# A change to a kernel

A Trainium2 kernel in Tile for eight cores. Each change is traced through the code before it is run; then its result is given, and at the end why.

## The inputs

From the reference program:

~~~python
D_MODEL = 1024
BATCH = 1
SEQ = 256
DEPTH = 1
CHUNK = 64
Q_BLOCK = 128
POOL_WINDOWS = (2, 4, 8, 16)
N_POOL_GROUPS = len(POOL_WINDOWS)
POOL_WIDTH = D_MODEL // 2
POOL_GROUP = POOL_WIDTH // N_POOL_GROUPS
N_HEADS = 4
HEAD_DIM = D_MODEL // 16
V_HEAD_DIM = 2 * HEAD_DIM
QK_WIDTH = N_HEADS * 2 * HEAD_DIM
ATTN_WIDTH = N_HEADS * V_HEAD_DIM
ROT_DIM = HEAD_DIM // 4
ROPE_THETA = 500000.0
N_BRANCHES = 2
IN_WIDTH = POOL_WIDTH + 2 * QK_WIDTH + ATTN_WIDTH + N_BRANCHES * D_MODEL
N_EXPERTS = 32
TOP_K = 4
D_EXPERT = D_MODEL
SWIGLU_LIMIT = 7.0
SWIGLU_ALPHA = 1.702
NORM_EPS = 1e-6
kernel_name = "hybrid_pool_diffattn_moe_block"
_drawn_inputs = setup_float32
def setup_float32(seed: int = 0) -> dict:
    key = jax.random.key(0)
    ks = jax.random.split(key, 26)
    f32 = jnp.float32
    nrm = lambda k, shape, sc: jax.random.normal(k, shape, f32) * sc
    L, D, E, F = DEPTH, D_MODEL, N_EXPERTS, D_EXPERT
    return {
        "x": nrm(ks[0], (BATCH, SEQ, D), 1.0),
        "mix_norm_g": 1.0 + nrm(ks[1], (L, D), 0.05),
        "w_in": nrm(ks[2], (L, D, IN_WIDTH), D ** -0.5),
        "b_branch_gate": nrm(ks[3], (L, N_BRANCHES * D), 0.02),
        "pool_w": nrm(ks[4], (L, N_POOL_GROUPS, POOL_GROUP, POOL_GROUP), POOL_GROUP ** -0.5),
        "pool_scale": 1.0 + nrm(ks[5], (L, POOL_WIDTH), 0.1),
        "pool_up": nrm(ks[6], (L, POOL_WIDTH, D), POOL_WIDTH ** -0.5),
        "q_norm_g": 1.0 + nrm(ks[7], (L, HEAD_DIM), 0.05),
        "k_norm_g": 1.0 + nrm(ks[8], (L, HEAD_DIM), 0.05),
        "lambda_q1": nrm(ks[9], (L, HEAD_DIM), 0.1),
        "lambda_k1": nrm(ks[10], (L, HEAD_DIM), 0.1),
        "lambda_q2": nrm(ks[11], (L, HEAD_DIM), 0.1),
        "lambda_k2": nrm(ks[12], (L, HEAD_DIM), 0.1),
        "subln_g": 1.0 + nrm(ks[13], (L, V_HEAD_DIM), 0.05),
        "attn_up": nrm(ks[14], (L, ATTN_WIDTH, D), ATTN_WIDTH ** -0.5),
        "w_out": nrm(ks[15], (L, D, D), D ** -0.5),
        "ffn_norm_g": 1.0 + nrm(ks[16], (L, D), 0.05),
        "router_w": nrm(ks[17], (L, D, E), D ** -0.5),
        "router_b": nrm(ks[18], (L, E), 0.01),
        "exp_w_gate": nrm(ks[19], (L, E, D, F), D ** -0.5),
        "exp_b_gate": nrm(ks[20], (L, E, F), 0.02),
        "exp_w_up": nrm(ks[21], (L, E, D, F), D ** -0.5),
        "exp_b_up": nrm(ks[22], (L, E, F), 0.02),
        "exp_w_down": nrm(ks[23], (L, E, F, D), F ** -0.5),
        "exp_b_down": nrm(ks[24], (L, E, D), 0.02),
    }
def setup_float32(seed=0):
    import zlib
    import numpy as np
    out = dict(_drawn_inputs(seed))
    spreads = {}
    factors = {'b_branch_gate': 3.16,
     'lambda_k1': 5.419,
     'exp_b_gate': 7.054,
     'exp_b_up': 8.0,
     'exp_b_down': 6.691}
    for name, (base, spread) in spreads.items():
        noise = np.random.default_rng([zlib.crc32(name.encode()), seed]).standard_normal(out[name].shape)
        drawn = base * np.exp(spread * noise) if base else spread * noise
        out[name] = __import__('jax').numpy.asarray(drawn.astype(out[name].dtype))
    for name, factor in factors.items():
        out[name] = (out[name] * factor).astype(out[name].dtype)
    return out
def setup_inputs():
    return {k: jnp.asarray(v).astype(jnp.bfloat16) for k, v in setup_float32(0).items()}
~~~

## The kernel

This version passes the check below. Parts that the changes do not touch are left out, as marked.

~~~python
import numpy as np
import ml_dtypes
import concourse.bass as bass
from concourse import mybir
from concourse.kernels.custom_comms.operand import get_peer_info
from concourse.libnrt import PhysicalAddress, logical_to_physical_core_id
BF = mybir.dt.bfloat16
F32 = mybir.dt.float32
ALU = mybir.AluOpType
ACTF = mybir.ActivationFunctionType
AX = mybir.AxisListType
ALL8 = ("core_a", "core_b", "hbm")
NE = 4
CAP = 64
ARMS = 512
THR = 64
EPS = 1e-6
DEPTH = 1 << 20
EARLY = 3 << 18
SHALLOW = ()
BLOCKS = ((0, 512), (512, 768), (768, 1024))
def input_shard_spec():
    return {
        "w_out": (None, ALL8[:2], None),
        "pool_up": (None, None, ALL8[:2]),
        "attn_up": (None, None, ALL8[:2]),
        "exp_w_gate": (None, ALL8, None, None),
        "exp_b_gate": (None, ALL8, None),
        "exp_w_up": (None, ALL8, None, None),
        "exp_b_up": (None, ALL8, None),
        "exp_w_down": (None, ALL8, None, None),
        "exp_b_down": (None, ALL8, None),
    }
# ... lines 34 to 78 left out
def kernel(tc, ins, outs):
# ... lines 80 to 88 left out
    with ExitStack() as st:
        cp = st.enter_context(tc.sbuf_pool(name="const", bufs=1))
# ... lines 91 to 93 left out
        def bank(i, shape, dt=F32, name="pb"):
            return pp.tile(shape, dt, name=f"{name}", tag=f"bank{i}")
        every = rp.tile([128, 8, 128], BF, name="every")
        big = rp.tile([128, 2048], BF, name="big")
        rs1 = rp.tile([128, 2, 1024], BF, name="rs1")
        H2 = rp.tile([128, 4, 2, 256], BF, name="H2")
        comb4 = rp.tile([128, 2, 4], F32, name="comb4")
# ... lines 101 to 104 left out
        rs2 += [rp.tile([128, 2, hi - lo], BF, name=f"rs2_{lo}")[:] for lo, hi in blocks[1:]]
        outg += [rp.tile([128, (hi - lo) // 128, 256], BF, name=f"outg_{lo}")[:] for lo, hi in blocks[1:]]
# ... lines 107 to 131 left out
        ones = cp.tile([128, 128], BF, name="ones")
        nc.vector.memset(ones[:], 1.0)
        half_c = cp.tile([128, 8], F32, name="half_c")
        nc.vector.memset(half_c[:], -0.5)
        epsc = cp.tile([128, 1], F32, name="epsc")
        nc.vector.memset(epsc[:], EPS)
        tl = cp.tile([128, 1], F32, name="tl")
        nc.scalar.activation(tl[:], epsc[:], ACTF.Sqrt)
        xt = cp.tile([128, 2, 1024], BF, name="xt", tag="A4", bufs=1)
        xr = ins["x"][0].rearrange("(h p) d -> p h d", p=128)
        nc.sync.dma_start(out=xt[:, 0, :], in_=xr[:, 0, :])
        comf = cp.tile([128, 144], F32, name="comf")
# ... lines 144 to 146 left out
        rows = cp.tile([28, 128], BF, name="rows")
# ... lines 148 to 150 left out
        rw = cp.tile([128, 4, 2, 32], BF, name="rw")
        nc.scalar.dma_start(out=rw[:].rearrange("p c j e -> p c (j e)"),
                          in_=ins["router_w"][0].rearrange("(c i j) e -> i c (j e)", c=4, j=2))
        rowg = cp.tile([3, 64], BF, name="rowg")
        rowb = cp.tile([8, 128], BF, name="rowb")
        nc.vector.memset(rowb[:], 0.0)
        ident = com[:, 0:128]
        onesf = cp.tile([128, 128], F32, name="onesf")
        nc.vector.memset(onesf[:], 1.0)
        ebias = cp.tile([128, 2, NE, 128], BF, name="ebias")
        bd = cp.tile([128, 1024], BF, name="bd")
# ... lines 162 to 164 left out
        wx = cp.tile([128, 8, 256], BF, name="wx", tag="q4", bufs=3)
        nc.sync.dma_start(out=wx[:], in_=w_in[:, :, bass.ds((pid % 4) * 512 + (pid // 4) * 256, 256)])
        core = cp.tile([128, 352], BF, name="core")
        nc.sync.dma_start(out=core[:], in_=t_core[bass.ds(pid, 1), :, :].rearrange("o p f -> p (o f)"))
        wg = cp.tile([128, 8, 256], BF, name="wg", tag="q4", bufs=3)
        nc.sync.dma_start(out=wg[:], in_=w_in[:, :, bass.ds((pid % 2) * 1024 + (pid // 2) * 256 + 2048, 256)])
        cf = comf[:, 96:144]
        msk = cp.tile([4, 512], BF, name="msk")
# ... lines 173 to 179 left out
        pw = cp.tile([128, 128], BF, name="pw")
        nc.sync.dma_start(out=pw[:], in_=ins["pool_w"][0, bass.ds(pid // 2, 1)].rearrange("o c d -> c (o d)"))
        up = cp.tile([128, 4, 256], BF, name="up")
# ... lines 183 to 187 left out
        wo = cp.tile([128, 2, 1024], BF, name="wo", tag="q4", bufs=3)
        nc.sync.dma_start(out=wo[:], in_=ins["w_out"][0].rearrange("(k p) d -> p k d", p=128))
        hG = [wp.tile([128, 1, 1024], BF, name=f"hG{i}", tag=f"hG{i}", bufs=1) for i in range(2)]
# ... lines 191 to 194 left out
        def load(key, shape, src):
            t = wp.tile(shape, BF, name="w_%s_%d_%d_%d" % key, tag="w", bufs=54)
            d = nc.sync.dma_start(out=t[:], in_=src)
            dmas.append((d.ins, shape[1] * shape[2] * 256))
            total = 0
            for prev, size in reversed(dmas):
                total += size
                if total > (EARLY if len(dmas) in SHALLOW else DEPTH):
                    tc.add_manual_dep(d.ins, prev.name, mybir.DependencyInfo(
                        mybir.DependencyClass.Sync, mybir.DependencyReason.DATA), reason="weight queue depth")
                    break
            wtiles[key] = t
# ... lines 207 to 223 left out
        def wdown(e, f, lo):
            if e < NE - 1:
                return wtiles["d", e, f, 0][:, 0, :], 0
            return wlast[lo, f], lo
        def after(d, e):
            tc.add_manual_dep(d.ins, e.ins.name, mybir.DependencyInfo(
                mybir.DependencyClass.NoSync, mybir.DependencyReason.DATA), reason="order")
            return d
        def after_h(d):
            return after(d, hd)
        def warm(n, d, b=7):
            pd = bank(b, [128, 256], name="pd")
            for _ in range(n):
                last = nc.tensor.matmul(pd[:], ones[:], core[:, 0:256], start=True, stop=True)
                if d is not None:
                    after(last, d)
            return last
# ... lines 241 to 243 left out
        junk = cp.tile([128, 1024], BF, name="junk")
        ss1 = cp.tile([128, 2], F32, name="ss1")
        r1 = cp.tile([128, 2], F32, name="r1")
        def rsqrt_of(dst, ss, n, scale):
            nc.vector.tensor_scalar(dst, ss, scale, EPS, ALU.mult, ALU.add)
            return nc.gpsimd.tensor_tensor(dst, dst, half_c[0:dst.shape[0], 0:n], ALU.pow)
        colsT = cp.tile([128, 11], F32, name="colsT")
        gm1 = cp.tile([128, 8], F32, name="gm1")
# ... lines 252 to 254 left out
        half_f = cp.tile([128, 8], F32, name="half_f")
        nc.vector.tensor_copy(half_f[:, 0:2], core[:, 256:258])
        nc.vector.tensor_copy(half_f[:, 2:8], core[:, 269:275])
        hT = [cp.tile([128, 2, 256], BF, name=f"hT{i}", tag=f"hx{i}", bufs=1) for i in range(4)]
# ... lines 259 to 264 left out
        s3 = cp.tile([3, 128], BF, name="s3")
# ... lines 266 to 271 left out
        cm = cp.tile([128, 2, 24], F32, name="cm")
# ... lines 273 to 277 left out
        G = cp.tile([128, 2, 4, 64], F32, name="G", tag="t2", bufs=5)
        SN = cp.tile([128, 2, 4, 16], F32, name="SN")
# ... lines 280 to 292 left out
        r1q = cp.tile([128, 2], F32, name="r1q")
        nc.vector.tensor_tensor(r1q[:], r1[:], r1[:], ALU.mult)
        nc.vector.tensor_scalar(r1q[:], r1q[:], 1.0 / 64, None, ALU.mult)
        diag = cp.tile([128, 2, 128], F32, name="diag", tag="diag", bufs=1)
        for h in range(2):
            nc.vector.tensor_scalar(diag[:, h, :], ident, r1[:, h:h + 1], None, ALU.mult)
        r1x = cp.tile([128, 2, 2], F32, name="r1x")
# ... lines 300 to 303 left out
        for i, src in enumerate((hT, hG)):
            for a in range(8):
                for h in range(2):
                    ht = nc.tensor.matmul(prj[:, h, :], src[a // 2][:, a % 2, 128 * h:128 * h + 128], wx[:, a, :],
                                          start=i + a + h == 0, stop=i == 1 and a == 7, skip_group_check=True)
        isel = cp.tile([128, 2, 128], BF, name="isel")
        for h in range(2):
            nc.vector.tensor_scalar(isel[:, h, :], ident, half_f[:, h:h + 1], None, ALU.mult)
        uind = cp.tile([4, 128], BF, name="uind")
        after_h(nc.vector.tensor_scalar(uind[:], msk[:, 0:128], half_f[0:4, 7:8], None, ALU.mult))
        qT = cp.tile([128, 2, 128], BF, name="qT")
        nc.vector.memset(qT[:], 0.0)
        sq = cp.tile([128, 8, 64], F32, name="sq", tag="t2", bufs=5)
        qk4 = prj[:].rearrange("p h (j d) -> p (h j) d", d=64)
        nc.scalar.activation(sq[:], qk4, ACTF.Square)
        ssq = cp.tile([128, 8], F32, name="ssq")
        qn = cp.tile([128, 8, 64], F32, name="qn", tag="t2", bufs=5)
        qr = cp.tile([128, 2, 2, 2, 64], BF, name="qr", tag="qr", bufs=1)
        rt = cp.tile([128, 8, 16], F32, name="rt")
# ... lines 323 to 343 left out
        colsB = cp.tile([128, 8], F32, name="colsB")
# ... lines 345 to 347 left out
        lp = cp.tile([64, 2], F32, name="lp")
# ... lines 349 to 351 left out
        s0 = cp.tile([8, 128], BF, name="s0")
# ... lines 353 to 355 left out
        gsub = cp.tile([128, 128], F32, name="gsub")
        after(nc.scalar.mul(gsub[:], pgs[:], 0.8), sv)
        cnt_i = cp.tile([128, 192], mybir.dt.int32, name="cnt_i", tag="ex0", bufs=1)
        after(nc.gpsimd.iota(cnt_i[:, 0:128], pattern=[[1, 128]], base=0, channel_multiplier=-1), last_row)
        nc.gpsimd.iota(cnt_i[:, 128:192], pattern=[[1, 64]], base=1, channel_multiplier=0)
        Lst = cp.tile([128, 128], BF, name="Lst")
        after(nc.vector.tensor_scalar(Lst[:], cnt_i[:, 0:128], 0.0, None, ALU.is_gt), sv)
        count = cp.tile([128, 64], F32, name="count")
        after(nc.vector.tensor_copy(count[:], cnt_i[:, 128:192]), sv)
        iota = count[:]
        if THR < CAP:
            first = cp.tile([128, 64], F32, name="first")
# ... lines 368 to 370 left out
        le = cp.tile([128, 2], F32, name="le")
        after(nc.scalar.activation(le[:], pls[:], ACTF.Exp), sv)
        lam = cp.tile([128, 1], F32, name="lam")
# ... lines 374 to 376 left out
        rB = cp.tile([128, 256], F32, name="rB", tag="rB", bufs=1)
# ... lines 378 to 387 left out
        kT = cp.tile([128, 256], BF, name="kT")
# ... lines 389 to 400 left out
        pT = cp.tile([128, 128], BF, name="pT")
# ... lines 402 to 404 left out
        mine = cp.tile([128, 2, 128], BF, name="mine")
        nc.scalar.activation(mine[:, 0, :], pyg[:], ACTF.Copy, scale=colsT[:, 10:11])
        mx = cp.tile([128, 2], F32, name="mx")
        nc.vector.reduce_max(mx[:], psc[:], AX.X)
        nmx = cp.tile([128, 2], F32, name="nmx")
        nc.vector.tensor_scalar(nmx[:], mx[:], -0.125, None, ALU.mult)
        ex = cp.tile([128, 2, 256], BF, name="ex", tag="t1", bufs=1)
        sm = cp.tile([128, 2], F32, name="sm")
        eT = cp.tile([128, 2, 256], BF, name="eT", tag="qr", bufs=1)
        po = bank(6, [128, 2, 128], name="po")
        for m in range(2):
            nc.scalar.activation(ex[:, m, :], psc[:, m, :], ACTF.Exp, bias=nmx[:, m:m + 1], scale=0.125,
                                 accum_out=sm[:, m:m + 1])
        for m in range(2):
            peT = bank(m, [128, 256], BF, name=f"peT{m}")
            for h in range(2):
                nc.tensor.transpose(peT[:, 128 * h:128 * h + 128], ex[:, m, 128 * h:128 * h + 128], ident)
            nc.vector.tensor_copy(eT[:, m, :], peT[:])
            for h in range(2):
                for i, r in enumerate((3,)):
                    pm = nc.tensor.matmul(po[:, m, :], eT[:, m, 128 * h:128 * h + 128], rcv[:, r, h, :], start=h == 0, stop=h == 1)
        warm(9, pm, 5)
        rs = cp.tile([128, 2], F32, name="rs")
        nc.vector.reciprocal(rs[:], sm[:])
        nc.vector.tensor_tensor(rs[:, 1:2], rs[:, 1:2], lam[:], ALU.mult)
        o1 = cp.tile([128, 128], F32, name="o1")
        nc.vector.tensor_scalar(o1[:], po[:, 0, :], rs[:, 0:1], None, ALU.mult)
        nc.vector.scalar_tensor_tensor(o1[:], po[:, 1, :], rs[:, 1:2], o1[:], ALU.mult, ALU.add)
        so = cp.tile([128, 1], F32, name="so")
        nc.scalar.activation(junk[:, 0:128], o1[:], ACTF.Square, accum_out=so[:])
        rsqrt_of(so[:], so[:], 1, 1.0 / 128)
        ob = cp.tile([128, 128], BF, name="ob")
        nc.vector.scalar_tensor_tensor(ob[:], o1[:], so[:], gsub[:], ALU.mult, ALU.mult)
        poT = bank(0, [128, 128], BF, name="poT")
        pot = nc.tensor.transpose(poT[:], ob[:], ident)
        warm(26, pot, 5)
        mo = nc.vector.tensor_copy(mine[:, 1, :], poT[:])
        send(S_O, 8, 4, lambda t: t % 2, lambda me, k: [(mine[:, k], every[:, me])])
        rb = cp.tile([1, 32], BF, name="rb")
        after(nc.gpsimd.dma_start(out=rb[:], in_=ins["router_b"][:, :]), pow1)
        g2r = cp.tile([4, 256], BF, name="g2r")
        after(nc.gpsimd.dma_start(out=g2r[:], in_=ins["ffn_norm_g"][0].rearrange("(c f) -> c f", c=4)), pow1)
        after(nc.gpsimd.dma_start(out=ebias[0:8, 0], in_=ins["exp_b_gate"][0].rearrange("e (a p) -> a e p", p=128)), pow1)
        after(nc.gpsimd.dma_start(out=ebias[0:8, 1], in_=ins["exp_b_up"][0].rearrange("e (a p) -> a e p", p=128)), pow1)
        after(nc.gpsimd.dma_start(out=bd[0:NE, :], in_=ins["exp_b_down"][0]), pow1)
        blk = cp.tile([128, 8, 64], BF, name="blk")
        nc.vector.tensor_copy(blk[:], ident[:, 0:8].unsqueeze(2).to_broadcast([128, 8, 64]))
        pg = bank(7, [128, 2, 256], name="pg")
        for s in range(2):
            for i, src in enumerate((hT, hG)):
                for a in range(8):
                    after(nc.tensor.matmul(pg[:, s, :], wg[:, a, 128 * s:128 * s + 128], src[a // 2][:, a % 2, :],
                                           start=i + a == 0, stop=i == 1 and a == 7), ht)
        th = cp.tile([128, 2, 256], F32, name="th", tag="t2", bufs=5)
        after(nc.vector.tensor_tensor(th[:], pg[:], rB[:].unsqueeze(1).to_broadcast([128, 2, 256]), ALU.mult), sv)
        for s in range(2):
            nc.scalar.activation(th[:, s, :], th[:, s, :], ACTF.Tanh, bias=colsT[:, 8 + s:9 + s], scale=0.5)
        px2 = bank(0, [128, 256], name="px2")
        def own_rows(src, first):
            for q in range(4):
                for h in range(2):
                    lhs = core[:, 288 + 32 * h:320 + 32 * h] if first else com[:, 128 + 32 * h:160 + 32 * h]
                    d = nc.tensor.matmul(px2[32 * q:32 * q + 32, :], lhs, src[:, h, 256 * q:256 * q + 256],
                                         start=first and h == 0, stop=not first and h == 1, skip_group_check=True)
            return d
        pre = own_rows(xt, True)
        pg2 = bank(1, [128, 256], name="pg2")
        pre = after(nc.tensor.matmul(pg2[:], msk[:, 384:512], g2r[:], start=True, stop=True), pre)
        g2b = cp.tile([128, 256], F32, name="g2b", tag="diag", bufs=1)
        after(nc.scalar.copy(g2b[:], pg2[:]), mo)
        sumq = cp.tile([128, 4, 32], F32, name="sumq")
        nc.vector.reduce_sum(sumq[:, 0, :], ident.rearrange("p (j m) -> p m j", j=4), AX.X)
        for j in range(1, 4):
            nc.vector.tensor_copy(sumq[:, j, :], sumq[:, 0, :])
        cc.wait_inc(S_O, 32, acquire=[every[:]])
        ev = every[:].rearrange("p r f -> p (r f)")
        mT = cp.tile([128, 2, 256], BF, name="mT")
        for k in range(2):
            py = bank(3 - k, [128, 256], name=f"py{k}")
            for g in range(4):
                after(nc.tensor.matmul(py[:], up[:, g, 128 * k:128 * k + 128], ev[:, 256 * g:256 * g + 256],
                                       start=g == 0, stop=g == 3), pre)
            nc.vector.scalar_tensor_tensor(mT[:, k, :], th[:, k, :], 1.0, py[:], ALU.add, ALU.mult)
        part = cp.tile([128, 2, 1024], BF, name="part", tag="B4", bufs=1)
        pxs = [bank(4 + i, [128, 512], name=f"px{i}") for i in range(4)]
        for k in range(2):
            for i in range(4):
                h, n = divmod(i, 2)
                nc.tensor.matmul(pxs[i][:], mT[:, k, 128 * h:128 * h + 128], wo[:, k, 512 * n:512 * n + 512],
                                 start=k == 0, stop=k == 1)
        for i in range(4):
            h, n = divmod(i, 2)
            if n == 0:
                nc.vector.tensor_scalar(part[:, h, 512 * n:512 * n + 512], pxs[i][:], 0.5, None, ALU.mult)
            else:
                nc.scalar.mul(part[:, h, 512 * n:512 * n + 512], pxs[i][:], 0.5)
        cc.remote_dma_broadcast_einops(rs1[:], part[:], remote_sem=S_R1, rearrange="R (S p) h c -> S (R p) h c")
        cc.wait_inc(S_R1, 16, acquire=[rs1[:]])
        own_rows(rs1, False)
        s2 = cp.tile([128, 2], F32, name="s2")
        nc.scalar.activation(junk[:, 0:256], px2[:], ACTF.Square, accum_out=s2[:, 0:1])
        x2 = cp.tile([128, 256], F32, name="x2")
        nc.vector.tensor_copy(x2[:], px2[:])
        ps2 = bank(1, [128, 1], name="ps2")
        nc.tensor.matmul(ps2[:], sumq[:].rearrange("p j m -> p (j m)"), s2[:, 0:1], start=True, stop=True)
        xg = cp.tile([128, 256], F32, name="xg", tag="rB", bufs=1)
        nc.vector.tensor_scalar(s2[:, 1:2], ps2[:], 1.0 / 1024, EPS, ALU.mult, ALU.add)
        nc.gpsimd.tensor_tensor(s2[:, 1:2], s2[:, 1:2], half_c[:, 0:1], ALU.pow)
        nc.vector.tensor_tensor(xg[:], x2[:], g2b[:], ALU.mult)
        h2 = cp.tile([128, 256], BF, name="h2")
        nc.vector.tensor_scalar(h2[:], xg[:], s2[:, 1:2], None, ALU.mult)
        send(S_H, 8, 8, lambda t: 0, lambda me, k: [
            (h2[16 * g:16 * g + 16, :], H2[16 * me:16 * me + 16, g // 2, g % 2, :]) for g in range(8)])
        h2l = cp.tile([128, 256], BF, name="h2l")
        nc.vector.scalar_tensor_tensor(h2l[:], xg[:], s2[:, 1:2], h2[:], ALU.mult, ALU.subtract)
        ph2 = bank(2, [128, 4, 128], BF, name="ph2")
        for j in range(4):
            nc.tensor.transpose(ph2[:, j, :], (h2, h2l)[j // 2][:, j % 2::2], ident)
        h2T = cp.tile([128, 4, 128], BF, name="h2T", tag="t1", bufs=1)
        nc.vector.tensor_copy(h2T[:], ph2[:])
        pl = bank(3, [32, 32], name="pl")
        nc.tensor.matmul(pl[:], ones[0:1, 0:32], rb[:], start=True, stop=False)
        for q in range(4):
            for j in range(4):
                mm = nc.tensor.matmul(pl[:], h2T[:, j, 32 * q:32 * q + 32], rw[:, q, j % 2, :], start=False,
                                      stop=q == 3 and j == 3)
        warm(23, mm)
        lg = cp.tile([32, 32], F32, name="lg")
        nc.vector.tensor_copy(lg[:], pl[:])
        m8 = cp.tile([32, 8], F32, name="m8")
        nc.vector.max(m8[:], lg[:])
        i8 = cp.tile([32, 8], mybir.dt.uint32, name="i8")
        nc.vector.max_index(i8[:], m8[:], lg[:])
        i4 = cp.tile([32, 4], F32, name="i4")
        nc.vector.tensor_scalar(i4[:], i8[:, 0:4], 1.0, None, ALU.add)
        nm = cp.tile([32, 1], F32, name="nm")
        nc.vector.tensor_scalar(nm[:], m8[:, 0:1], -1.0, None, ALU.mult)
        e4 = cp.tile([32, 4], F32, name="e4")
        se = cp.tile([32, 1], F32, name="se")
        nc.scalar.activation(e4[:], m8[:, 0:4], ACTF.Exp, bias=nm[:], accum_out=se[:])
        nc.vector.reciprocal(se[:], se[:])
        oh = cp.tile([32, 4, 32], F32, name="oh")
        nc.vector.tensor_tensor(oh[:], count[0:32, 0:32].unsqueeze(1).to_broadcast([32, 4, 32]),
                                i4[:].unsqueeze(2).to_broadcast([32, 4, 32]), ALU.is_equal)
        nc.vector.tensor_tensor(oh[:], oh[:], e4[:].unsqueeze(2).to_broadcast([32, 4, 32]), ALU.mult)
        cb = cp.tile([32, 32], F32, name="cb")
        nc.vector.reduce_sum(cb[:], oh[:].rearrange("p k e -> p e k"), AX.X)
        nc.vector.tensor_scalar(cb[:], cb[:], se[:], None, ALU.mult)
        cc.remote_dma_broadcast_einops(comb4[:], cb[:], remote_sem=S_C, rearrange="R (h p) (S e) -> S (R p) h e",
                                       sizes={"p": 16, "e": 4})
        cc.wait_inc(S_H, 64, acquire=[H2[:]])
        cc.wait_inc(S_C, 16, acquire=[comb4[:]])
        sel = cp.tile([128, 2, 4], BF, name="sel")
        nc.vector.tensor_scalar(sel[:], comb4[:], 0.0, None, ALU.is_gt)
        ppos = bank(0, [128, 2, 4], name="ppos")
        nc.tensor.matmul(ppos[:, 0, :], Lst[:], sel[:, 0, :], start=True, stop=True)
        nc.tensor.matmul(ppos[:, 1, :], ones[:], sel[:, 0, :], start=True, stop=False)
        nc.tensor.matmul(ppos[:, 1, :], Lst[:], sel[:, 1, :], start=False, stop=True)
        pcnt = bank(3, [128, 4], name="pcnt")
        for h in range(2):
            mm = nc.tensor.matmul(pcnt[:], ones[:], sel[:, h, :], start=h == 0, stop=h == 1)
        mm = warm(3, mm)
        nover = cp.tile([128, 8], F32, name="nover")
        over = cp.tile([128, 4, 4], F32, name="over")
        for k in range(4):
            nc.vector.tensor_scalar(over[:, :, k], pcnt[:], float(THR + CAP * k), None, ALU.is_gt)
        nc.vector.reduce_sum(nover[:, 0:4], over[:], AX.X)
        nc.vector.reduce_sum(nover[:, 4:5], over[:].rearrange("p e k -> p (e k)"), AX.X)
        nover_i = cp.tile([128, 8], mybir.dt.int32, name="nover_i")
        nc.vector.tensor_copy(nover_i[:, 0:5], nover[:, 0:5])
        slot = cp.tile([128, 8], F32, name="slot")
        nc.vector.scalar_tensor_tensor(slot[:], ppos[:].rearrange("p h e -> p (h e)"), 1.0,
                                       sel[:].rearrange("p h e -> p (h e)"), ALU.add, ALU.mult)
        P = cp.tile([128, 2, 4 * CAP], BF, name="P")
        for e in range(NE):
            nc.vector.tensor_tensor(P[:, :, CAP * e:CAP * e + CAP], iota.unsqueeze(1).to_broadcast([128, 2, CAP]),
                                    slot[:].rearrange("p (h e) -> p h e", h=2)[:, :, e:e + 1].to_broadcast([128, 2, CAP]),
                                    ALU.is_equal)
        P8 = P[:].rearrange("p h (e s) -> p (h e) s", e=4)
        cw = cp.tile([128, 8], F32, name="cw")
        nc.vector.tensor_scalar(cw[:], comb4[:].rearrange("p h e -> p (h e)"), 0.5, None, ALU.mult)
        Pw = cp.tile([128, 2, 4 * CAP], BF, name="Pw")
        cpad = cp.tile([128, 2, 128], BF, name="cpad")
        nc.vector.memset(cpad[:], 0.0)
        XT = []
        def gather(e, mm=mm):
            px = bank(2 + e, [128, 8, CAP], name=f"pxt{e}")
            x_ = cp.tile([128, 8, CAP], BF, name=f"XT{e}", tag=f"hx{e}", bufs=1)
            for i in range(2):
                for a in range(4 * i, 4 * i + 4):
                    for h in range(2):
                        after(nc.tensor.matmul(px[:, a, :], H2[:, a // 2, h, 128 * (a % 2):128 * (a % 2) + 128],
                                               P[:, h, CAP * e:CAP * e + CAP], start=h == 0, stop=h == 1), mm)
                if i == 0:
                    nc.vector.tensor_copy(x_[:, 0:4, :], px[:, 0:4, :])
                else:
                    nc.scalar.copy(x_[:, 4:8, :], px[:, 4:8, :])
            XT.append(x_)
        gather(0)
        gather(1)
        halves = {}
        def half_up(e, j, fill=()):
            if e == 1 and j == 1:
                overflow()
            k = ("exp_w_gate", "exp_w_up")[j]
            ps = bank(j, [128, 512], name=f"pgu{e}_{j}")
            seq(nc.tensor.matmul(ps[:], ebias[:, j, e, :], blk[:].rearrange("p f s -> p (f s)"), start=True, stop=False,
                                 skip_group_check=True))
            fill = list(fill)
            for a in range(8):
                if fill:
                    fill.pop(0)()
                w = wtiles[k, e, a, 0][:, 0, :]
                for f in range(8):
                    seq(nc.tensor.matmul(ps[:, 64 * f:64 * f + 64], w[:, 128 * f:128 * f + 128], XT[e][:, a, :],
                                         start=False, stop=a == 7, skip_group_check=True))
            if j == 0:
                g = cp.tile([128, 512], F32, name="ge", tag="q4", bufs=3)
                nc.vector.tensor_scalar(g[:], ps[:], 7.0, None, ALU.min)
                t = cp.tile([128, 512], F32, name="te", tag="t2", bufs=5)
                nc.scalar.activation(t[:], g[:], ACTF.Tanh, scale=0.851)
                nc.vector.scalar_tensor_tensor(t[:], t[:], 1.0, g[:], ALU.add, ALU.mult)
                halves[0] = t
            else:
                a_ = cp.tile([128, 8, CAP], BF, name="ae", tag="ae", bufs=2)
                u = cp.tile([128, 512], F32, name="ue", tag="q4", bufs=3)
                nc.vector.tensor_scalar(u[:], ps[:], 7.0, -7.0, ALU.min, ALU.max)
                nc.vector.scalar_tensor_tensor(a_[:].rearrange("p f s -> p (f s)"), u[:], 1.0, halves[0][:],
                                               ALU.add, ALU.mult)
                halves[2] = a_
                return a_
        last_mm = None
        def seq(d):
            nonlocal last_mm
            if last_mm is not None:
                after(d, last_mm)
            last_mm = d
            return d
        def swiglu(pg_, pu_, dst, n):
            g = cp.tile([n, 512], F32, name="ge", tag="q4", bufs=3)
            nc.vector.tensor_scalar(g[:], pg_, 7.0, None, ALU.min)
            t = cp.tile([n, 512], F32, name="te", tag="q4", bufs=3)
            nc.scalar.activation(t[:], g[:], ACTF.Tanh, scale=0.851)
            u = cp.tile([n, 512], F32, name="ue", tag="q4", bufs=3)
            nc.vector.tensor_scalar(u[:], pu_, 7.0, -7.0, ALU.min, ALU.max)
            nc.vector.scalar_tensor_tensor(t[:], t[:], 1.0, g[:], ALU.add, ALU.mult)
            nc.vector.scalar_tensor_tensor(dst, u[:], 1.0, t[:], ALU.add, ALU.mult)
        part2 = [cp.tile([128, 2, hi - lo], BF, name=f"part2_{lo}", tag=("A4", "hx0", "hx1")[i], bufs=1) for i, (lo, hi) in enumerate(blocks)]
        fin = [cp.tile([128, 256], BF, name=f"fin_{lo}") for lo, hi in blocks]
        orr = out[0].rearrange("(h p) d -> p h d", p=128)
        def overflow():
            total = nc.values_load(nover_i[0:1, 4:5], min_val=0, max_val=16)
            with tc.If(total > 0):
                with tc.For_i(0, NE, 1) as e:
                    rest = cp.tile([128, 2], F32, name="rest")
                    nc.vector.tensor_scalar(rest[:], slot[:].rearrange("p (h e) -> p h e", h=2)[:, :, bass.ds(e, 1)]
                                            .rearrange("p h o -> p (h o)"), float(-THR), None, ALU.add)
                    we = cp.tile([128, 2], F32, name="we")
                    nc.vector.tensor_copy(we[:], cw[:].rearrange("p (h e) -> p h e", h=2)[:, :, bass.ds(e, 1)]
                                          .rearrange("p h o -> p (h o)"))
                    eb = [cp.tile([1, 1024], BF, name=f"eb{j}", tag="t2", bufs=5) for j in range(2)]
                    for j, k in enumerate(("exp_b_gate", "exp_b_up")):
                        nc.gpsimd.dma_start(out=eb[j][:], in_=ins[k][0, bass.ds(e, 1), :])
                    n_e = nc.values_load(nover_i[0:1, bass.ds(e, 1)], min_val=0, max_val=4)
                    with tc.For_i(0, n_e, 1):
                        Po = cp.tile([128, 2, CAP], BF, name="Po")
                        Pwo = cp.tile([128, 2, CAP], BF, name="Pwo")
                        for h in range(2):
                            nc.vector.tensor_scalar(Po[:, h, :], count[:], rest[:, h:h + 1], None, ALU.is_equal)
                            nc.vector.tensor_scalar(Pwo[:, h, :], Po[:, h, :], we[:, h:h + 1], None, ALU.mult)
                        nc.vector.tensor_scalar(rest[:], rest[:], float(-CAP), None, ALU.add)
                        pxo = bank(2, [128, 8, CAP], name="pxo")
                        for a in range(8):
                            for h in range(2):
                                nc.tensor.matmul(pxo[:, a, :], H2[:, a // 2, h, 128 * (a % 2):128 * (a % 2) + 128], Po[:, h, :],
                                                 start=h == 0, stop=h == 1)
                        XO = cp.tile([128, 8, CAP], BF, name="XO", tag="hx0", bufs=1)
                        nc.vector.tensor_copy(XO[:], pxo[:])
                        pto = bank(3, [128, 256], BF, name="pto")
                        for i in range(2):
                            for h in range(2):
                                nc.tensor.transpose(pto[64 * i:64 * i + 64, 128 * h:128 * h + 128], Pwo[:, h, :], ident)
                        PTo = cp.tile([128, 256], BF, name="PTo", tag="qr", bufs=1)
                        nc.vector.tensor_copy(PTo[:], pto[:])
                        def piece(k, q):
                            t = cp.tile([128, 2, 1024], BF, name="wo_piece", tag="A4" if q % 2 == 0 else "B4", bufs=1)
                            nc.gpsimd.dma_start(out=t[:], in_=ins[k][0, bass.ds(e, 1), 256 * q:256 * q + 256, :]
                                                .rearrange("o (a p) f -> p (o a) f", p=128))
                            return t
                        pgu = [bank(2 + j, [128, 512], name=f"pgo{j}") for j in range(2)]
                        for j, k in enumerate(("exp_w_gate", "exp_w_up")):
                            for n in range(2):
                                nc.tensor.matmul(pgu[j][64 * n:64 * n + 64, :], ones[0:1, 0:64],
                                                 eb[j][:, 512 * n:512 * n + 512], start=True, stop=False, skip_group_check=True)
                            for q in range(4):
                                w = piece(k, q)
                                for i in range(2):
                                    for n in range(2):
                                        nc.tensor.matmul(pgu[j][64 * n:64 * n + 64, :], XO[:, 2 * q + i, :],
                                                         w[:, i, 512 * n:512 * n + 512],
                                                         start=False, stop=q == 3 and i == 1, skip_group_check=True)
                        as_ = cp.tile([128, 512], BF, name="as_", tag="t2", bufs=5)
                        swiglu(pgu[0][:], pgu[1][:], as_[:], 128)
                        pao = [bank(2 + n, [128, 4, CAP], BF, name=f"pao{n}") for n in range(2)]
                        for f in range(8):
                            r = 64 * (f // 4)
                            nc.tensor.transpose(pao[f // 4][:, f % 4, :], as_[r:r + 64, 128 * (f % 4):128 * (f % 4) + 128],
                                                ident[r:r + 64, r:r + 64])
                        ao = cp.tile([128, 8, CAP], BF, name="ao", tag="ae", bufs=2)
                        for n in range(2):
                            nc.vector.tensor_copy(ao[:, 4 * n:4 * n + 4, :], pao[n][:])
                        yo_ = bank(3, [128, 512], name="yo_")
                        for q in range(4):
                            w = piece("exp_w_down", q)
                            for n in range(2):
                                for i in range(2):
                                    nc.tensor.matmul(yo_[64 * n:64 * n + 64, :], ao[:, 2 * q + i, :],
                                                     w[:, i, 512 * n:512 * n + 512], start=q == 0 and i == 0,
                                                     stop=q == 3 and i == 1, skip_group_check=True)
                        yo = cp.tile([128, 512], BF, name="yo", tag="t2", bufs=5)
                        nc.vector.tensor_copy(yo[:], yo_[:])
                        for n in range(2):
                            for h in range(2):
                                nc.tensor.matmul(acc[h][n][:], PTo[64 * n:64 * n + 64, 128 * h:128 * h + 128],
                                                 yo[64 * n:64 * n + 64, :], start=False, stop=False,
                                                 skip_group_check=True)
        flip = [0]
        def evac(dst, src):
            flip[0] ^= 1
            if flip[0]:
                nc.vector.tensor_copy(dst, src)
            else:
                nc.scalar.copy(dst, src)
        def tables():
            gather(2)
            gather(3)
            nc.vector.tensor_tensor(Pw[:].rearrange("p h (e s) -> p (h e) s", e=4), P8,
                                    cw[:].unsqueeze(2).to_broadcast([128, 8, CAP]), ALU.mult)
            nc.vector.tensor_copy(cpad[:, :, 0:4], comb4[:])
            pwt = [bank(6 + i, [128, 2, 256], BF, name=f"pwt{i}") for i in range(2)]
            pct = bank(2, [128, 256], BF, name="pct")
            for e in (0, 2, 3):
                for i in range(2):
                    es = i if e == 0 else e
                    for h in range(2):
                        nc.tensor.transpose(pwt[e // 2][64 * i:64 * i + 64, e % 2, 128 * h:128 * h + 128],
                                            Pw[:, h, CAP * es:CAP * es + CAP], ident)
            for h in range(2):
                nc.tensor.transpose(pct[:, 128 * h:128 * h + 128], cpad[:, h, :], ident)
            PwT = cp.tile([128, 4, 256], BF, name="PwT")
            for i in range(2):
                nc.vector.tensor_copy(PwT[:, 2 * i:2 * i + 1 + i, :], pwt[i][:, 0:1 + i])
            combT = cp.tile([128, 256], BF, name="combT")
            nc.scalar.copy(combT[:], pct[:])
            acc = [[bank(4 + 2 * h + n, [128, 512], name=f"acc{h}{n}") for n in range(2)] for h in range(2)]
            for h in range(2):
                for n in range(2):
                    nc.tensor.matmul(acc[h][n][:], combT[:, 128 * h:128 * h + 128], bd[:, 512 * n:512 * n + 512],
                                     start=True, stop=False, skip_group_check=True)
            return PwT, acc
        def down_one(e, acts, between=None):
            yb = [bank(2 + n, [128, 512], name=f"yb{e}{n}") for n in range(2)]
            y = cp.tile([128, 1024], BF, name="y", tag="t2", bufs=5)
            def chunk(n, q):
                lo, hi = 512 * n, 512 * n + 512
                for i in range(2):
                    if e == 1:
                        w = wdown(i, q, lo)[0]
                        seq(nc.tensor.matmul(yb[n][64 * i:64 * i + 64, :], acts[i][:, q, :], w[:, lo:hi],
                                             start=q == 0, stop=q == 7, skip_group_check=True))
                        continue
                    w, off = wdown(e, 2 * q + i, lo)
                    seq(nc.tensor.matmul(yb[n][64 * i:64 * i + 64, :], acts[0][:, 2 * q + i, :], w[:, lo:hi],
                                         start=q == 0, stop=q == 3, skip_group_check=True))
            def done(n):
                evac(y[:, 512 * n:512 * n + 512], yb[n][:])
            nq = 8 if e == 1 else 4
            for q in range(nq):
                chunk(0, q)
            done(0)
            rest = [lambda q=q: chunk(1, q) for q in range(nq)] + [lambda: done(1)]
            if between is not None:
                between(rest)
            else:
                for r in rest:
                    r()
            def spread():
                for n in range(2):
                    for h in range(2):
                        seq(nc.tensor.matmul(acc[h][n][:], PwT[:, e if e > 1 else 0, 128 * h:128 * h + 128],
                                             y[:, 512 * n:512 * n + 512], start=False, stop=False, skip_group_check=True))
            return spread
        def skip():
            pass
        def both(fs):
            return lambda: [f() for f in fs]
        half_up(0, 0)
        act0 = half_up(0, 1)
        PwT, acc = tables()
        half_up(1, 0)
        act1 = half_up(1, 1)
        half_up(2, 0)
        spread = down_one(1, (act0, act1))
        act2 = half_up(2, 1)
        spread()
        half_up(3, 0)
        spread = down_one(2, (act2,), lambda rest: half_up(3, 1, [skip, skip, skip, both(rest[:2]), skip, skip, both(rest[2:4]), rest[4]]))
        act = halves[2]
        spread()
        last_mm = warm(6, last_mm, 3)
        e = NE - 1
        y = cp.tile([128, 1024], BF, name="y", tag="t2", bufs=5)
        free = iter((0, 1, 2, 3))
        quarters = [[(c, bank(next(free), [128, 256], name=f"yl{c}")) for c in range(lo, hi, 256)] for lo, hi in blocks]
        prev = last_mm
        def order(d):
            nonlocal prev
            if prev is not None:
                after(d, prev)
            prev = d
        def down(b, q0, q1):
            lo = blocks[b][0]
            ds = []
            for q in range(q0, q1):
                for c, yq in quarters[b]:
                    for i in range(2):
                        w = wdown(e, 2 * q + i, lo)[0]
                        order(nc.tensor.matmul(yq[64 * i:64 * i + 64, :], act[:, 2 * q + i, :], w[:, c - lo:c - lo + 256],
                                               start=q == 0, stop=q == 3, skip_group_check=True))
        def scatter(b):
            lo, hi = blocks[b]
            n = lo // 512
            cols = slice(lo - 512 * n, hi - 512 * n)
            for j, (c, yq) in enumerate(quarters[b]):
                if j == 0:
                    nc.scalar.copy(y[:, c:c + 256], yq[:])
                else:
                    nc.vector.tensor_copy(y[:, c:c + 256], yq[:])
            for h in range(2):
                order(nc.tensor.matmul(acc[h][n][:, cols], PwT[:, e, 128 * h:128 * h + 128], y[:, lo:hi],
                                       start=False, stop=True, skip_group_check=True))
            nc.scalar.copy(part2[b][:, 0, :], acc[0][n][:, cols])
            nc.vector.tensor_copy(part2[b][:, 1, :], acc[1][n][:, cols])
            cc.remote_dma_broadcast_einops(rs2[b], part2[b][:], remote_sem=sems2[b][0],
                                           rearrange="R (S p) h c -> S (R p) h c")
        down(0, 0, 4)
        scatter(0)
        down(1, 0, 4)
        down(2, 0, 2)
        scatter(1)
        down(2, 2, 4)
        scatter(2)
        for b, (blo, bhi) in enumerate(blocks):
            s_r, s_o = sems2[b]
            cc.wait_inc(s_r, 16, acquire=[rs2[b]])
            q0, q1 = blo // 256, bhi // 256
            rows_ = slice(32 * q0, 32 * q1)
            pf = bank(b % 2, [128, 256], name=f"pf{b}")
            for q in range(q0, q1):
                for h in range(2):
                    sm_ = nc.tensor.matmul(pf[32 * q:32 * q + 32, :], com[:, 128 + 32 * h:160 + 32 * h],
                                     rs2[b][:, h, 256 * q - blo:256 * q - blo + 256], start=h == 0, stop=h == 1,
                                     skip_group_check=True)
                    after(sm_, prev)
            nc.vector.tensor_tensor(fin[b][rows_, :], pf[rows_, :], x2[rows_, :], ALU.add)
            cc.remote_dma_broadcast_einops(outg[b], fin[b][rows_, :], remote_sem=s_o, repeat="R (g p) c -> S (R p) g c", sizes={"p": 16})
            cc.wait_inc(s_o, 16, acquire=[outg[b]])
            for q in range(q0, q1):
                nc.sync.dma_start(out=orr[:, :, 256 * q:256 * q + 256], in_=outg[b][:, 2 * (q - q0):2 * (q - q0) + 2, :])
~~~

## The check

Each version is built for the chip and then run in the instruction-level simulator with its race detector on. The run must end, and the outputs must be finite and agree with the reference within bounds. A version can fail by a data race, a semaphore race, a deadlock, NaN or inf, wrong values, a read of memory that it has not written, or a refusal by the build. The simulator fills memory that was never written with NaN and refuses most reads of bytes that still belong to an earlier tile. Tile gives a tile its slot at its first write; tiles of one tag take their slots in the order in which the code first writes them, while other ready work may be reordered; a deadlock over slots is found when the kernel is built. The race detector takes semaphore waits and drains, with what follows from them, as order. Queue order serves between TensorE's matmuls and transposes, except in the row-tile case below; on another engine it does not order a compute instruction's write after an earlier compute instruction's read, whatever the distance. It also counts as data races, when nothing orders them, two engines on one PSUM bank and 32-partition quadrant, reads included; two matmuls from different row tiles of one tiling mode into one bank and quadrant; and two Pool instructions in which different Q7 cores both read or both write the same 16 partitions, the cores being counted from each operand's start partition. A wait on an engine's compute instruction covers its earlier compute instructions. Most reads of SBUF or PSUM bytes last written under another tensor's name are refused, padding included.

## Change 1, to the kernel above

~~~diff
--- before.py
+++ after.py
@@ -604,8 +604,6 @@
         gather(1)
         halves = {}
         def half_up(e, j, fill=()):
-            if e == 1 and j == 1:
-                overflow()
             k = ("exp_w_gate", "exp_w_up")[j]
             ps = bank(j, [128, 512], name=f"pgu{e}_{j}")
             seq(nc.tensor.matmul(ps[:], ebias[:, j, e, :], blk[:].rearrange("p f s -> p (f s)"), start=True, stop=False,
@@ -626,7 +624,7 @@
                 nc.vector.scalar_tensor_tensor(t[:], t[:], 1.0, g[:], ALU.add, ALU.mult)
                 halves[0] = t
             else:
-                a_ = cp.tile([128, 8, CAP], BF, name="ae", tag="ae", bufs=2)
+                a_ = cp.tile([128, 8, CAP], BF, name="ae", tag="ae", bufs=3)
                 u = cp.tile([128, 512], F32, name="ue", tag="q4", bufs=3)
                 nc.vector.tensor_scalar(u[:], ps[:], 7.0, -7.0, ALU.min, ALU.max)
                 nc.vector.scalar_tensor_tensor(a_[:].rearrange("p f s -> p (f s)"), u[:], 1.0, halves[0][:],
@@ -710,7 +708,7 @@
                             r = 64 * (f // 4)
                             nc.tensor.transpose(pao[f // 4][:, f % 4, :], as_[r:r + 64, 128 * (f % 4):128 * (f % 4) + 128],
                                                 ident[r:r + 64, r:r + 64])
-                        ao = cp.tile([128, 8, CAP], BF, name="ao", tag="ae", bufs=2)
+                        ao = cp.tile([128, 8, CAP], BF, name="ao", tag="ae", bufs=3)
                         for n in range(2):
                             nc.vector.tensor_copy(ao[:, 4 * n:4 * n + 4, :], pao[n][:])
                         yo_ = bank(3, [128, 512], name="yo_")
@@ -804,6 +802,7 @@
         half_up(1, 0)
         act1 = half_up(1, 1)
         half_up(2, 0)
+        overflow()
         spread = down_one(1, (act0, act1))
         act2 = half_up(2, 1)
         spread()
~~~

### Trace

1. Hunks, in order.
 - `half_up` loses `if e == 1 and j == 1: overflow()`.
 - In `half_up`, tag "ae" goes from `bufs=2` to `bufs=3`.
 - In `overflow`, `ao` gets the same count.
 - `overflow()` now stands after `half_up(2, 0)`, before `spread = down_one(1, (act0, act1))`. The block touches banks 2 and 3, `acc` in banks 4–7, and tags t2, q4, hx0, qr, A4, B4, ae.

2. Names. `overflow` reads `acc`, `slot`, `cw` and `H2`. `PwT, acc = tables()` runs before `half_up(1, 0)`, so `acc` is bound at both the old and the new call. Nothing is read earlier than its writer.

3. Does tag "ae" hold enough? `act0` is written in `half_up(0, 1)` and `act1` in `half_up(1, 1)`, and both are read by `acts[i][:, q, :]` in `down_one(1, ...)`, after the block. `ao` is a third live tile, written and read in each inner trip. With two slots `ao` could never get one; with three it does. On each trip `ao` ends with the last `yo_` matmul. `act2` is first written after `down_one(1)`, and `act` for expert 3 later, when `ao`, `act0` and `act1` are finished. Both declarations say 3. Closed.

4. Does tag "t2", five slots, still fit? At the old place `te` of expert 1 was live, with `eb0`, `eb1`, `as_` and `yo`: five. Now `te` of expert 1 ends at the `a_` write of `half_up(1, 1)`, and `te` of expert 2 (`halves[0] = t`) is live across the block: 1 + 2 + 1 + 1 = 5. `y` of `down_one(1)` comes after the block, when the four are dead, and `half_up(2, 1)` then reads the still-held `te`. First-write order is te2, eb0, eb1, as_, yo, y. No tile waits for one that follows it.

5. Tag "q4", three slots. `ge` of expert 2 is last read by `nc.vector.scalar_tensor_tensor(t[:], t[:], 1.0, g[:], ...)`, before the block. `ue` of expert 1 is last read in the `a_` write. `swiglu` then uses g, t and u: three, all dead before `ue` of expert 2.

6. Single-slot tags.
 - hx0: `XT[0]` is last read in `half_up(0, 1)`, so `XO` may follow; `part2[1]` comes much later.
 - qr: `eT` is finished before `PTo`.
 - A4 and B4: `xt` and `part` end before routing; `part2[0]` is first written in `scatter(0)`.
 - `XT[2]` and `XT[3]` are in hx2 and hx3, outside the block.

7. PSUM banks 2 and 3. `pxt0`, `pxt1` and `pct` are evacuated; `yb1` is first written after the block. `pgu2_0` is in bank 0 and `pgu1_1` in bank 1, outside the block's 2 and 3. Could an evacuation collide with a matmul in the same bank? Each bank tag's reuse waits on its earlier tile's accessors, and the block's tiles take that same route.

8. Accumulation. The bias matmul in `tables` has `start=True` on each whole `acc` bank; the block and the first `spread()` both use `start=False`. The Trainium skill states that a matmul without the first flag adds where the bit is set, and the bias matmul sets all 512 columns on every quadrant. No later `start=True` touches banks 4–7 before the last scatter. The block still precedes the first `spread()`, and its terms are the same.
 Do row tiles meet? `PTo[64 * n:...]` writes `acc[h][n]`: half 0 goes to banks 4 and 6, half 1 to 5 and 7, so a bank sees one half. The neighbouring bias and spread matmuls use all rows; no new full-row neighbour lands there, since `half_up(2, 0)` writes bank 0 and `down_one(1)` writes banks 2 and 3.

9. Could the If/loop wait on weights for ever? `piece` uses A4/B4 on the gpsimd queue, not tag "w". The tiles read before the block are 16 + 16 + 8 = 40 gate and up tiles, none of which needs a release from the block or from `down_one`. The load order is left out. `seq` chains `half_up(2, 0)` to `down_one(1)`, forward only, so no edge runs back into the block.

10. Space. One slot is 8 × 64 × 2 = 1024 bytes. Printed tiles:
 - const: 74,784 before
 - weights and hG: 54 × 2048 + 4096 = 114,688
 - receive pool: 18,464

 The sum is 207,936, now 208,960, against about 208 KiB: about 3,900 bytes left. Some lines are left out, so the total cannot be closed; this remains a risk of refusal.

11. `half_up(1, 1)` now directly follows `half_up(1, 0)`. It reads `halves[0]` of expert 1 before `half_up(2, 0)` replaces the name, so expert 1 keeps its own gate half. `half_up(2, 1)` likewise finds expert 2's.

12. Weighing. The riskiest new access is the `ao` write while `act0` and `act1` are held; `tag="ae", bufs=3` closes it. No ordering, value or slot fault was found. What remains is the doubt over the space total. The forecast is a pass.

Verdict before the run: it passes the check (chance of passing: 84 in 100).

### Result

The version passed the check.

## Why change 1 passed

A near version deadlocked:

~~~text
concourse.bass_interp.DeadlockException: Deadlock detected!
Tile ao_3083 (needed by I-2930, BassTileConditionalBlock from kernel.py::655) is waiting for a slot of tag 'ae' of pool 'const' (bufs=2); all of that tag's slots are held by ae_2628, ae_2841.
[cut]
~~~

From that version to this one:

~~~diff
--- before.py
+++ after.py
@@ -625,5 +625,5 @@
                 halves[0] = t
             else:
-                a_ = cp.tile([128, 8, CAP], BF, name="ae", tag="ae", bufs=2)
+                a_ = cp.tile([128, 8, CAP], BF, name="ae", tag="ae", bufs=3)
                 u = cp.tile([128, 512], F32, name="ue", tag="q4", bufs=3)
                 nc.vector.tensor_scalar(u[:], ps[:], 7.0, -7.0, ALU.min, ALU.max)
@@ -709,5 +709,5 @@
                             nc.tensor.transpose(pao[f // 4][:, f % 4, :], as_[r:r + 64, 128 * (f % 4):128 * (f % 4) + 128],
                                                 ident[r:r + 64, r:r + 64])
-                        ao = cp.tile([128, 8, CAP], BF, name="ao", tag="ae", bufs=2)
+                        ao = cp.tile([128, 8, CAP], BF, name="ao", tag="ae", bufs=3)
                         for n in range(2):
                             nc.vector.tensor_copy(ao[:, 4 * n:4 * n + 4, :], pao[n][:])
~~~

The place most likely to break is tag "ae". After the move, `overflow()` stands between `act1 = half_up(1, 1)` and `spread = down_one(1, (act0, act1))`. `down_one(1)` reads both tiles through `acts[i][:, q, :]`, so both hold slots while the conditional block needs one for `ao`.

The near version kept `bufs=2` on both declarations, and its message says this: `ao_3083`, needed by the `BassTileConditionalBlock`, waits for a slot of 'ae' held by `ae_2628` and `ae_2841`. Those are `act0` and `act1`: the message does not give those names, but only `half_up` makes tiles named `ae`, and only its calls `half_up(0, 1)` and `half_up(1, 1)` write one before the block. Their last readers come after the block in the code and write the `yb` tiles in banks 2 and 3, whose tags the block's own tiles first write before them; the block is scheduled as one unit, so neither slot can come free first.

`bufs=3` in `half_up` and in `overflow` gives `ao` its own slot. In the kernel before the change two were enough, because `overflow()` ran at the start of `half_up(1, 1)`, before its `a_` was written: only `act0` and `ao` were live.

The deciding rule, that tiles of one tag share `bufs` slots and a tile waits for its slot at its first write, comes from the rules given with the check and is confirmed by the message. The extra slot costs 1024 bytes per partition, and the build accepted it.

On a chip. No chip run of this version is shown, and a pass in the simulator leaves that open.

The trace in hindsight. The forecast was right. Step 3 decided it: with two slots `ao` "could never get one; with three it does", as the near run shows. Step 4's count of five for t2 (`te` of expert 2, two `eb`, `as_`, `yo`, with `te` of expert 1 dead) holds, and step 9's 40 tiles recount as 16 + 16 + 8.

Step 8 holds in "no new full-row neighbour lands there": with the block moved, the TensorE writes to the `acc` banks around it are still the bias matmuls of `tables` before it and the first `spread()`, with `PwT[:, 0, ...]` over all 128 rows, after it, as they were before the change.

Step 10 could not see the left-out lines; the pass settles that space doubt. Step 9 left the load order unseen; the pass settles it for this build.

To carry over. When a block that allocates from a shared tag moves past the write of another tile of that tag, count that tag's tiles that are first written before the block and last read in it or after it, and add all those that the block itself first writes: if the sum is at most `bufs`, the tag holds enough.
